# A change to a kernel

A Trainium2 kernel in Tile. Each change is traced through the code before it is run; then its result is given, and at the end why.

## The inputs

From the reference program:

~~~python
D_MODEL = 2048
BATCH = 1
SEQ = 256
DEPTH = 1
PLE_DIM = 256
D_FF = ((8 * D_MODEL // 3 + 255) // 256) * 256
MIX_WIDTH = D_MODEL
GDN_HEAD_DIM = 128
GDN_WIDTH = MIX_WIDTH // 2
GDN_HEADS = GDN_WIDTH // GDN_HEAD_DIM
SSM_HEAD_DIM = 64
SSM_WIDTH = MIX_WIDTH - GDN_WIDTH
SSM_HEADS = SSM_WIDTH // SSM_HEAD_DIM
SSM_GROUPS = 2
SSM_STATE = 128
CONV_K = 4
CHUNK = 64
EPS = 1e-6
GDN_QKV_DIM = 3 * GDN_WIDTH
SSM_XBC_DIM = SSM_WIDTH + 2 * SSM_GROUPS * SSM_STATE
IN_SIZES = (GDN_QKV_DIM, GDN_WIDTH, GDN_HEADS, GDN_HEADS, SSM_WIDTH, SSM_XBC_DIM, SSM_HEADS)
IN_DIM = sum(IN_SIZES)
IN_SPLITS = tuple(int(s) for s in np.cumsum(IN_SIZES)[:-1])
kernel_name = 'hybrid_gdn_ssd_macaron_block'
~~~

The reference program's inputs, by name, type and shape:

~~~text
x: float32 [1, 256, 2048]
p: float32 [1, 1, 256, 256]
ffn1_norm: float32 [1, 2048]
ffn1_w_gate: float32 [1, 2048, 5632]
ffn1_w_up: float32 [1, 2048, 5632]
ffn1_w_down: float32 [1, 5632, 2048]
mix_norm: float32 [1, 2048]
w_in: float32 [1, 2048, 6688]
gdn_conv_w: float32 [1, 4, 3072]
gdn_a_log: float32 [1, 8]
gdn_dt_bias: float32 [1, 8]
gdn_out_norm: float32 [1, 128]
ssm_conv_w: float32 [1, 4, 1536]
ssm_conv_b: float32 [1, 1536]
ssm_a_log: float32 [1, 16]
ssm_dt_bias: float32 [1, 16]
ssm_d: float32 [1, 16]
ssm_out_norm: float32 [1, 1024]
w_out: float32 [1, 2048, 2048]
ffn2_norm: float32 [1, 2048]
ffn2_w_gate: float32 [1, 2048, 5632]
ffn2_w_up: float32 [1, 2048, 5632]
ffn2_w_down: float32 [1, 5632, 2048]
ple_norm: float32 [1, 2048]
ple_w_gate: float32 [1, 2048, 2048]
ple_w_proj: float32 [1, 256, 2048]
ple_post_norm: float32 [1, 2048]
final_norm: float32 [2048]
~~~

## The kernel

This version passes the check below. Parts that the changes do not touch are left out, as marked.

~~~python
from contextlib import ExitStack
import numpy as np
import concourse.bass as bass
import concourse.tile as tile
from concourse import mybir
from concourse._compat import with_exitstack
F32 = mybir.dt.float32
F32R = mybir.dt.float32r
AF = mybir.ActivationFunctionType
ALU = mybir.AluOpType
PSUM = bass.MemoryType.PSUM
P = 128
PIECE = 1024
T = 256
D = 2048
KD = D // P
F = 5632
NF = F // P
HF = NF // 2
# ... lines 20 to 22 left out
EPS = 1e-6
BIG = -1e30
PARAMS = [
    ("ffn1", 16), ("mix", 16), ("ffn2", 16), ("ple", 16), ("post", 16), ("final", 16),
    ("gconv", 96), ("sconv", 48), ("sbias", 12), ("snorm", 8), ("gnorm", 1), ("sd", 8),
# ... lines 28 to 30 left out
_o = 0
for _n, _c in PARAMS:
# ... lines 33 to 47 stand in the diff
    nc = tc.nc
    act, dve, pool, pe = nc.scalar, nc.vector, nc.gpsimd, nc.tensor
    cp = ctx.enter_context(tc.tile_pool(name="cp", bufs=1))
    rawp = ctx.enter_context(tc.tile_pool(name="rawp", bufs=3))
    hip = ctx.enter_context(tc.tile_pool(name="hip", bufs=4))
# ... lines 53 to 60 stand in the diff
    part = cp.tile([P, NPAR], F32, name="part")
    cont = cp.tile([P, NCON], F32, name="cont")
    ones = cp.tile([P, P], F32, name="ones")
# ... lines 64 to 85 stand in the diff
        hi = hip.tile([P, PIECE], F32R, tag="hi", name="hi")[:, :n]
        lo = lop.tile([P, PIECE], F32R, tag="lo", name="lo")[:, :n]
        act.copy(hi, src)
        dve.tensor_tensor(out=lo, in0=src, in1=hi.bitcast(F32), op=ALU.subtract)
        return hi.rearrange("p (k m) -> p k m", m=P), lo.rearrange("p (k m) -> p k m", m=P)
    def chain(ps, hi, lo, ah, al, ks, first=True, last=True):
        for i, (w, k) in enumerate(ks):
# ... lines 93 to 109 stand in the diff
        act.activation(xh[:, k, :], hT[:, k, :], AF.Copy, scale=w)
        dve.scalar_tensor_tensor(out=xl[:, k, :], in0=hT[:, k, :], scalar=w, in1=xh[:, k, :].bitcast(F32),
                                 op0=ALU.mult, op1=ALU.subtract)
    def sumsq(acc, src, first):
        if first:
            act.activation(acc, src, AF.Square)
            return
        sq = tp.tile([P, 2, T], F32, tag="sq", name="sq", bufs=1)
        act.activation(sq, src, AF.Square)
        pool.tensor_tensor(out=acc, in0=acc, in1=sq, op=ALU.add)
    def rsq(m, n, name):
        y = small.tile([P, n], F32, tag=f"rsq{n}", name=name)
        pool.tensor_tensor(out=y, in0=m, in1=mhalf[:, :n], op=ALU.pow)
        t = small.tile([P, n], F32, tag=f"rsqt{n}", name=name + "t")
        dve.tensor_tensor(out=t, in0=y, in1=y, op=ALU.mult)
        dve.scalar_tensor_tensor(out=t, in0=t, scalar=-0.5, in1=m, op0=ALU.mult, op1=ALU.mult)
        dve.scalar_tensor_tensor(out=y, in0=t, scalar=1.5, in1=y, op0=ALU.add, op1=ALU.mult)
# ... lines 127 to 169 stand in the diff
                    act.activation(s, t, AF.Silu)
                    dve.tensor_tensor(out=s, in0=u, in1=s, op=ALU.mult)
                    act.copy(hh[:, f:f + 2, :], s)
                    dve.tensor_tensor(out=hl[:, f:f + 2, :], in0=s, in1=hh[:, f:f + 2, :].bitcast(F32),
                                      op=ALU.subtract)
                for o in range(0, KD, 2):
                    ps = mm_bank("d")
                    for j in range(2):
                        product(ps[:, j, :], [wd[half, o + j, q] for q in range(2)], hh, hl, list(range(HF)))
                    t = ft.tile([P, 2, T], F32, tag="t", name="t")
                    dve.tensor_tensor(out=t, in0=ps, in1=over(rh, 2), op=ALU.mult)
                    dve.tensor_tensor(out=hT[:, o:o + 2, :], in0=hT[:, o:o + 2, :], in1=t, op=ALU.add)
                    if half == 1:
                        split_x(o, next_name)
                        split_x(o + 1, next_name)
                        sumsq(new, hT[:, o:o + 2, :], o == 0)
        return new
    acc = new_acc()
    for k in range(KD):
# ... lines 189 to 202 stand in the diff
        dve.tensor_scalar(gcw, pv("gconv").rearrange("p (t k) -> p t k", k=4), 0.5, None, op0=ALU.mult)
        scw = mp.tile([P, 12, 4], F32, name="scw")
        dve.tensor_scalar(scw, pv("sconv").rearrange("p (t k) -> p t k", k=4), 0.5, None, op0=ALU.mult)
        scb = mp.tile([P, 12], F32, name="scb")
        dve.tensor_scalar(scb, pv("sbias"), 0.5, None, op0=ALU.mult)
        raw = load(wnar)
        ps = mm_bank("nar")
        for k in range(0, KD, 8):
# ... lines 211 to 218 left out
        sT = tp.tile([P, 2, T], F32, tag="sq", name="sT", bufs=1)[0:32, 0, :]
        dve.tensor_tensor(out=sT, in0=ps[0:32, 0, :], in1=r[0:32, :], op=ALU.mult)
        ps = mx_bank("scp")
# ... lines 222 to 225 left out
        sp = mp.tile([P, 2, 24], F32, name="sp")
# ... lines 227 to 231 left out
        act.activation(s1, s1, AF.Exp, scale=-1.0)
# ... lines 233 to 237 left out
        for n in (15, 13, 11, 9, 7, 5, 3):
            dve.scalar_tensor_tensor(out=s3, in0=s3, scalar=2.0 / n, in1=s2, op0=ALU.add, op1=ALU.mult)
        dve.scalar_tensor_tensor(out=s3, in0=s3, scalar=2.0, in1=s1, op0=ALU.add, op1=ALU.mult)
        dve.scalar_tensor_tensor(out=sp, in0=sp, scalar=0.0, in1=s3, op0=ALU.max, op1=ALU.add)
# ... lines 242 to 283 stand in the diff
                else:
                    act.activation(u[:, j, :], cin[:, j, 0:T], AF.Identity, bias=cb[:, j:j + 1],
                                   scale=cw[:, j, 0:1])
# ... lines 287 to 298 stand in the diff
            return t
# ... lines 300 to 423 stand in the diff
            dve.tensor_tensor(out=rq2, in0=rq2, in1=so, op=ALU.mult)
            dve.tensor_scalar(rq2, rq2, EPS, None, op0=ALU.add)
            ro = rsq(rq2, 4, "ro")
# ... lines 427 to 471 stand in the diff
                    pe.transpose(ps[:, (2 * c + j) * P:(2 * c + j + 1) * P], XS[:, j, c * P:(c + 1) * P], ident)
            xd = m2.tile([P, 2, 4, 64], F32, tag="xd", name="xd", bufs=1)
            for c in range(2):
                dve.tensor_tensor(out=xd[:, c], in0=ps[:, c * T:(c + 1) * T].rearrange("p (h v) -> p h v", h=4),
                                  in1=dt[:, c, h0:h0 + 4].unsqueeze(2).to_broadcast([P, 4, 64]), op=ALU.mult)
# ... lines 477 to 507 stand in the diff
            dve.tensor_tensor(out=er, in0=ps[:, 0:T].rearrange("p (j l) -> p j l", j=2), in1=er, op=ALU.mult)
            for j in range(2):
                t = 2 * i + j
# ... lines 511 to 538 stand in the diff
            ps = mm_bank("wo")
            for j in range(2):
                product(ps[:, j, :], [wout[o + j]], oh, ol, order)
            dve.tensor_tensor(out=hT[:, o:o + 2, :], in0=hT[:, o:o + 2, :], in1=ps, op=ALU.add)
# ... lines 543 to 559 stand in the diff
            for o in range(0, 8, 2):
                if o % 4 == 0:
                    hi, lo = split(raw[:, o * 2 * P:(o + 4) * 2 * P])
                ps = mm_bank("pj")
                for j in range(2):
                    chain(ps[:, j, :], hi, lo, ph, pl, [(2 * (o % 4 + j) + k, k) for k in range(2)])
# ... lines 566 to 596 stand in the diff
    return np.ascontiguousarray(a[tiles]).reshape(len(tiles), P, k)
def _down(w):
    a = w.reshape(2, 2, QF, P, KD, P).transpose(0, 4, 1, 3, 2, 5)
    return np.ascontiguousarray(a).reshape(2, KD, 2, P, QF * P)
def _up(g, u):
    both = np.stack([_columns(g, list(range(NF))), _columns(u, list(range(NF)))], axis=1)
# ... lines 603 to 605 left out
def kernel(**inputs):
# ... lines 607 to 612 left out
    gdn = []
# ... lines 614 to 651 left out
    for name, arr in arrays.items():
        arr = np.ascontiguousarray(arr)
        feeds[f"in_{name}"] = arr
        args.append(nc.dram_tensor(f"in_{name}", arr.shape, mybir.dt.from_np(arr.dtype), kind="ExternalInput").ap())
    args.append(nc.dram_tensor("out_T", (P, KD, T), F32, kind="ExternalOutput").ap())
# ... lines 657 to 661 left out
~~~

## The check

Each version is built for the chip and then run in the instruction-level simulator with its race detector on. The run must end, and the outputs must be finite and agree with the reference within bounds. A version can fail by a data race, a semaphore race, a deadlock, NaN or inf, wrong values, a read of memory that it has not written, or a refusal by the build. The simulator fills memory that was never written with NaN and refuses most reads of bytes that still belong to an earlier tile. Tile gives a tile its slot at its first write; tiles of one tag take their slots in the order in which the code first writes them, while other ready work may be reordered; a deadlock over slots is found when the kernel is built. The race detector takes semaphore waits and drains, with what follows from them, as order. Queue order serves between TensorE's matmuls and transposes, except in the row-tile case below; on another engine it does not order a compute instruction's write after an earlier compute instruction's read, whatever the distance. It also counts as data races, when nothing orders them, two engines on one PSUM bank and 32-partition quadrant, reads included; two matmuls from different row tiles of one tiling mode into one bank and quadrant; and two Pool instructions in which different Q7 cores both read or both write the same 16 partitions, the cores being counted from each operand's start partition. A wait on an engine's compute instruction covers its earlier compute instructions. Most reads of SBUF or PSUM bytes last written under another tensor's name are refused, padding included.

## Change 1, to the kernel above

~~~diff
--- before.py
+++ after.py
@@ -33,15 +33,18 @@
     POFF[_n] = (_o, _c)
     _o += _c
 NPAR = _o
-LEVELS = [1, 2, 4, 8, 16, 32, 64]
-NCON = P * (3 + len(LEVELS) + 1)
+BS = 16
+LEVELS = [16, 32, 64]
+WAIT = 6
+NCON = P * (3 + len(LEVELS))
+PER = BS * P + BS
+NSC = 4 * (P // BS) * PER
 def constant_pack():
     i = np.arange(P)
     r, c = i[:, None], i[None, :]
     parts = [r == c, r <= c, np.where(r <= c, 0.0, BIG)]
     for s in LEVELS:
         parts.append((r // (2 * s) == c // (2 * s)) & ((r // s) % 2 == 1) & ((c // s) % 2 == 0))
-    parts.append(parts[3].T)
     return np.concatenate([np.asarray(a, np.float32) for a in parts], axis=1)
 @with_exitstack
 def tile_hybrid_block(ctx, tc, xT, pT, con, par, wgu1, wd1, wnar, win, wout, wgu2, wd2, wproj, wple, outT):
@@ -53,8 +56,8 @@
     lop = ctx.enter_context(tc.tile_pool(name="lop", bufs=4))
     small = ctx.enter_context(tc.tile_pool(name="small", bufs=2))
     tp = ctx.enter_context(tc.tile_pool(name="tp", bufs=2))
-    psm = ctx.enter_context(tc.tile_pool(name="psm", bufs=5, space=PSUM))
-    psx = ctx.enter_context(tc.tile_pool(name="psx", bufs=3, space=PSUM))
+    psm = ctx.enter_context(tc.tile_pool(name="psm", bufs=4, space=PSUM))
+    psx = ctx.enter_context(tc.tile_pool(name="psx", bufs=4, space=PSUM))
     hT = cp.tile([P, KD, T], F32, name="hT")
     xh = cp.tile([P, KD, T], F32R, name="xh")
     xl = cp.tile([P, KD, T], F32R, name="xl")
@@ -64,22 +67,18 @@
     pool.memset(ones, 1.0)
     ident, upper, cmask = (cont[:, i * P:(i + 1) * P] for i in range(3))
     lmask = {s: cont[:, (3 + i) * P:(4 + i) * P] for i, s in enumerate(LEVELS)}
-    lmask_t = cont[:, (3 + len(LEVELS)) * P:(4 + len(LEVELS)) * P]
     def pv(name):
         o, c = POFF[name]
         return part[:, o:o + c]
     def over(ap, n):
-        return ap.unsqueeze(1).to_broadcast([P, n, ap.shape[-1]])
+        return ap.unsqueeze(1).to_broadcast([ap.shape[0], n, ap.shape[-1]])
     def mm_bank(name):
         return psm.tile([P, 2, T], F32, tag="mm", name=name)
     def mx_bank(name):
         return psx.tile([P, 512], F32, tag="mx", name=name)
-    def load(src, pieces=1):
-        n = src.shape[-1]
+    def load(src):
         raw = rawp.tile([P, 2048], F32, tag="raw", name="raw")
-        st = n // pieces
-        for i in range(pieces):
-            nc.sync.dma_start(raw[:, i * st:(i + 1) * st], src[:, i * st:(i + 1) * st])
+        nc.sync.dma_start(raw[:, :src.shape[-1]], src)
         return raw
     def split(src):
         n = src.shape[-1]
@@ -93,17 +92,25 @@
             pe.matmul(ps, hi[:, w, :], ah[:, k, :], start=first and i == 0, stop=False)
             pe.matmul(ps, hi[:, w, :], al[:, k, :], start=False, stop=False)
             pe.matmul(ps, lo[:, w, :], ah[:, k, :], start=False, stop=last and i == len(ks) - 1)
-    def product(ps, srcs, ah, al, ks, pieces=1):
+    def product(ps, srcs, ah, al, ks, step=PIECE // P):
         done, total = 0, len(ks)
         for src in srcs:
-            raw = load(src, pieces)
-            n = src.shape[-1] // P
-            st = PIECE // P
-            for w in range(0, n, st):
-                m = min(st, n - w)
+            raw = first.pop() if first else load(src)
+            n = total // len(srcs)
+            for w in range(0, n, step):
+                m = min(step, n - w)
                 hi, lo = split(raw[:, w * P:(w + m) * P])
                 chain(ps, hi, lo, ah, al, [(i, ks[done + i]) for i in range(m)], done == 0, done + m == total)
                 done += m
+                tick()
+    side = []
+    def tick():
+        for g in list(side):
+            if next(g, g) is g:
+                side.remove(g)
+    def drain(gens):
+        while any(g in side for g in gens):
+            tick()
     full = list(range(KD))
     def split_x(k, wname):
         w = pv(wname)[:, k:k + 1]
@@ -127,43 +134,48 @@
         return y
     mhalf = cp.tile([P, 16], F32, name="mhalf")
     pool.memset(mhalf, -0.5)
-    def token_rstd(acc, width, name):
-        ps = mx_bank(name + "ps")
-        for c in range(2):
-            for j in range(2):
-                pe.matmul(ps[:, c:c + 1], acc[:, j, c * P:(c + 1) * P], ones[:, 0:1], start=j == 0, stop=j == 1)
+    def row_rstd(squares, width, name):
         m = small.tile([P, 2], F32, tag="rm", name=name + "m")
-        dve.tensor_scalar(m, ps[:, 0:2], 1.0 / width, EPS, op0=ALU.mult, op1=ALU.add)
-        return rsq(m, 2, name)
-    def row_rstd(acc, width, name):
-        y = token_rstd(acc, width, name)
+        banks = [mx_bank(f"{name}{c}") for c in range(2)]
+        for i, sq in enumerate(squares):
+            for c, ps in enumerate(banks):
+                pe.matmul(ps[:, 0:1], sq[:, c * P:(c + 1) * P], ones[:, 0:1], start=i == 0,
+                          stop=i == len(squares) - 1)
+        for c, ps in enumerate(banks):
+            dve.tensor_scalar(m[:, c:c + 1], ps[:, 0:1], 1.0 / width, EPS, op0=ALU.mult, op1=ALU.add)
+        y = rsq(m, 2, name)
         ps = mx_bank(name + "row")
         for c in range(2):
             pe.matmul(ps[:, c * P:(c + 1) * P], y[:, c:c + 1].to_broadcast([P, P]), ident, start=True, stop=True)
         return ps[:, :T]
+    def halves(acc):
+        return [acc[:, 0, :], acc[:, 1, :]]
     def new_acc():
         return tp.tile([P, 2, T], F32, tag="acc", name="acc")
     nc.scalar.dma_start(part, par)
+    nc.scalar.dma_start(cont[:, :P], con[:, :P])
+    raw = rawp.tile([P, 2048], F32, tag="raw", name="raw")
     for k in range(0, KD, 4):
-        nc.gpsimd.dma_start(hT[:, k:k + 4, :], xT[:, k:k + 4, :])
-    nc.scalar.dma_start(cont, con)
-    def ffn(wgu, wd, wname, acc, next_name, first_pieces=1):
+        nc.sync.dma_start(hT[:, k:k + 4, :], xT[:, k:k + 4, :])
+        nc.sync.dma_start(raw[:, k * P:(k + 4) * P], wgu1[0, 0, :, k * P:(k + 4) * P])
+    first = [raw]
+    def ffn(wgu, wd, acc, next_name):
         with tc.tile_pool(name="hid", bufs=1) as hp, tc.tile_pool(name="ft", bufs=2) as ft:
             hh = hp.tile([P, HF, T], F32R, name="hh")
             hl = hp.tile([P, HF, T], F32R, name="hl")
             r = hp.tile([P, T], F32, name="r")
             rh = hp.tile([P, T], F32, name="rh")
-            row = row_rstd(acc, D, "ffn")
-            dve.tensor_copy(r, row)
-            act.mul(rh, row, 0.5)
             new = new_acc()
             for half in range(2):
                 for f in range(0, HF, 2):
                     g, u = mm_bank("g"), mm_bank("u")
                     for j in range(2):
                         for b, ps in ((0, g), (1, u)):
-                            product(ps[:, j, :], [wgu[half * HF + f + j, b]], xh, xl, full, first_pieces)
-                            first_pieces = 1
+                            product(ps[:, j, :], [wgu[half * HF + f + j, b]], xh, xl, full, 4 if first else 8)
+                    if half == 0 and f == 0:
+                        row = row_rstd(halves(acc), D, "ffn")
+                        dve.tensor_copy(r, row)
+                        act.mul(rh, row, 0.5)
                     t = ft.tile([P, 2, T], F32, tag="t", name="t")
                     s = ft.tile([P, 2, T], F32, tag="s", name="s")
                     dve.tensor_tensor(out=t, in0=g, in1=over(r, 2), op=ALU.mult)
@@ -189,14 +201,16 @@
         split_x(k, "ffn1")
         if k % 2:
             sumsq(acc, hT[:, k - 1:k + 1, :], k == 1)
-    acc = ffn(wgu1, wd1, "ffn1", acc, "mix", 4)
+    acc = ffn(wgu1, wd1, acc, "mix")
+    nc.gpsimd.dma_start(cont[:, P:], con[:, P:])
     with ExitStack() as mix:
         mp = mix.enter_context(tc.tile_pool(name="mp", bufs=1))
         m2 = mix.enter_context(tc.tile_pool(name="m2", bufs=2))
         oT = mp.tile([P, GH, T], F32, name="oT")
+        yT = mp.tile([P, 8, T], F32, name="yT")
         r = mp.tile([P, T], F32, name="r")
         rh = mp.tile([P, T], F32, name="rh")
-        row = row_rstd(acc, D, "mix")
+        row = row_rstd(halves(acc), D, "mix")
         dve.tensor_copy(r, row)
         act.mul(rh, row, 0.5)
         gcw = mp.tile([P, 24, 4], F32, name="gcw")
@@ -242,42 +256,43 @@
         dt = sp[:, :, 8:24]
         ea = mp.tile([P, 24], F32, name="ea")
         act.activation(ea, pv("alog"), AF.Exp)
-        gl = mp.tile([P, 2, 24], F32, name="gl")
-        dve.scalar_tensor_tensor(out=gl, in0=sp, scalar=-1.0, in1=over(ea, 2), op0=ALU.mult, op1=ALU.mult)
+        gl = mp.tile([P, 2, 32], F32, name="gl")
+        pool.memset(gl[:, :, 24:32], 0.0)
+        dve.scalar_tensor_tensor(out=gl[:, :, 0:24], in0=sp, scalar=-1.0, in1=over(ea, 2), op0=ALU.mult, op1=ALU.mult)
         beta = mp.tile([P, 2, GH], F32, name="beta")
         act.activation(beta, sc[:, :, 24:32], AF.Exp, scale=-1.0)
         dve.tensor_scalar(beta, beta, 1.0, None, op0=ALU.add)
         dve.reciprocal(beta, beta)
         ps = mx_bank("gcp")
-        pe.matmul(ps[:, 0:48], upper, gl.rearrange("p c n -> p (c n)"), start=True, stop=True)
-        pe.matmul(ps[:, 48:72], ones, gl[:, 0, :], start=True, stop=True)
+        pe.matmul(ps[:, 0:64], upper, gl.rearrange("p c n -> p (c n)"), start=True, stop=True)
+        pe.matmul(ps[:, 64:88], ones, gl[:, 0, 0:24], start=True, stop=True)
         gc = mp.tile([P, 2, 24], F32, name="gc")
-        dve.tensor_copy(gc, ps[:, 0:48].rearrange("p (c n) -> p c n", c=2))
+        dve.tensor_copy(gc, ps[:, 0:64].rearrange("p (c n) -> p c n", c=2)[:, :, 0:24])
         ngc = mp.tile([P, 2, 24], F32, name="ngc")
         dve.tensor_scalar(ngc, gc, -1.0, None, op0=ALU.mult)
+        ps = mx_bank("gct")
+        pe.matmul(ps[0:64, 0:P], gl.rearrange("p c n -> p (c n)"), upper, start=True, stop=True)
+        gct = m2.tile([64, P], F32, tag="gct", name="gct", bufs=1)
+        dve.tensor_copy(gct, ps[0:64, 0:P])
+        rows = tc.dram_tile([2, 32, P], F32, name="rows")
+        nc.gpsimd.dma_start(rows.rearrange("c n i -> (c n) i"), gct)
         egc = mp.tile([P, GH], F32, name="egc")
         act.activation(egc, gc[:, 1, 0:GH], AF.Exp)
         negc = mp.tile([P, GH], F32, name="negc")
         dve.tensor_scalar(negc, egc, -1.0, None, op0=ALU.mult)
         dte = mp.tile([P, 24], F32, name="dte")
-        dve.tensor_tensor(out=dte, in0=ps[:, 48:72], in1=gc[:, 0, :], op=ALU.subtract)
+        dve.tensor_tensor(out=dte, in0=ps[:, 64:88], in1=gc[:, 0, :], op=ALU.subtract)
         act.activation(dte, dte, AF.Exp)
-        cins = []
-        for i in range(2):
-            t = mp.tile([P, 2, T + 3], F32, name=f"cin{i}")
-            pool.memset(t[:, :, 0:3], 0.0)
-            cins.append(t)
-        turn = [0]
+        cin = mp.tile([P, 2, T + 3], F32, name="cin")
+        pool.memset(cin[:, :, 0:3], 0.0)
         def project(w0):
             ps = mm_bank("p")
             for j in range(2):
                 product(ps[:, j, :], [win[w0 + j]], xh, xl, full)
             return ps
         def conv_silu(ps, cw, cb, outs):
-            cin = cins[turn[0] % 2]
-            turn[0] += 1
             dve.tensor_tensor(out=cin[:, :, 3:], in0=ps, in1=over(r, 2), op=ALU.mult)
-            u = m2.tile([P, 2, T], F32, tag="u", name="u")
+            u = m2.tile([P, 2, T], F32, tag="u", name="u", bufs=1)
             for j in range(2):
                 if cb is None:
                     act.activation(u[:, j, :], cin[:, j, 0:T], AF.Copy, scale=cw[:, j, 0:1])
@@ -287,12 +302,12 @@
                 for k in range(1, 4):
                     dve.scalar_tensor_tensor(out=u[:, j, :], in0=cin[:, j, k:k + T], scalar=cw[:, j, k:k + 1],
                                              in1=u[:, j, :], op0=ALU.mult, op1=ALU.add)
-            th = m2.tile([P, 2, T], F32, tag="th", name="th")
+            th = m2.tile([P, 2, T], F32, tag="th", name="th", bufs=1)
             act.activation(th, u, AF.Tanh)
             dve.scalar_tensor_tensor(out=outs, in0=th, scalar=1.0, in1=u, op0=ALU.add, op1=ALU.mult)
         def silu_gate(ps):
-            t = m2.tile([P, 2, T], F32, tag="u", name="zt")
-            th = m2.tile([P, 2, T], F32, tag="th", name="zth")
+            t = m2.tile([P, 2, T], F32, tag="u", name="zt", bufs=1)
+            th = m2.tile([P, 2, T], F32, tag="th", name="zth", bufs=1)
             dve.tensor_tensor(out=t, in0=ps, in1=over(rh, 2), op=ALU.mult)
             act.activation(th, t, AF.Tanh)
             dve.scalar_tensor_tensor(out=t, in0=th, scalar=1.0, in1=t, op0=ALU.add, op1=ALU.mult)
@@ -300,124 +315,154 @@
         def split_o(k, src, n):
             act.copy(oh[:, k:k + n, :], src)
             dve.tensor_tensor(out=ol[:, k:k + n, :], in0=src, in1=oh[:, k:k + n, :].bitcast(F32), op=ALU.subtract)
-        def decay(cols, c, name):
-            ps = mx_bank(name)
-            n = len(cols)
-            for m, (cc, col) in enumerate(cols):
-                pe.matmul(ps[:, m * P:(m + 1) * P], gl[:, cc, col:col + 1].to_broadcast([P, P]), upper,
-                          start=True, stop=True)
-            d = m2.tile([P, n, P], F32, tag="dec", name=name + "d")
-            dve.tensor_tensor(out=d, in0=ps.rearrange("p (n i) -> p n i", i=P), in1=over(cmask, n), op=ALU.add)
-            for m, (cc, col) in enumerate(cols):
-                act.activation(d[:, m, :], d[:, m, :], AF.Exp, bias=ngc[:, cc, col:col + 1])
+        def decay(src, c, name):
+            d = m2.tile([P, 4, P], F32, tag="dec", name=name)
+            nc.gpsimd.dma_start(d.rearrange("p (c n) i -> p c n i", c=src.shape[0]),
+                                src.unsqueeze(0).to_broadcast([P, *src.shape]))
+            pool.tensor_tensor(out=d, in0=d, in1=over(cmask, 4), op=ALU.add)
+            for m in range(4):
+                act.activation(d[:, m, :], d[:, m, :], AF.Exp, bias=c[m])
             return d
+        blocks = [[tc.dram_tile([NSC], F32, name=f"blk{n}{i}") for n in "lxy"] for i in range(2)]
+        def whole(t):
+            return t.rearrange("(m x) -> m x", x=NSC // 4)[:, 0:P * P].rearrange("m (p f) -> p m f", f=P)
+        def diagonal(t):
+            return t.rearrange("(b x) -> b x", x=PER)[:, :BS * P].rearrange("b (i s) -> b i s", s=P)[:, :, 0:BS]
+        zero = m2.tile([P, 4, P], F32, tag="dec", name="zero")
+        pool.memset(zero, 0.0)
+        for bl in blocks:
+            for t in bl[1:]:
+                nc.gpsimd.dma_start(whole(t), zero)
+        NB = 4 * (P // BS)
         def gdn_pair(i, KQ, V):
             h0 = 2 * i
             mats = [(c, hh) for c in range(2) for hh in range(2)]
             tok = [slice(c * P, (c + 1) * P) for c in range(2)]
-            ps = mx_bank("ss")
-            for kq in range(2):
-                sq = m2.tile([P, 2, T], F32, tag="th", name="ksq")
-                act.activation(sq, KQ[:, :, kq, :], AF.Square)
-                for m, (c, hh) in enumerate(mats):
-                    pe.matmul(ps[:, kq * 4 + m:kq * 4 + m + 1], sq[:, hh, tok[c]], ones[:, 0:1],
-                              start=True, stop=True)
+            d = decay(rows[:, h0:h0 + 2, :], [ngc[:, c, h0 + hh:h0 + hh + 1] for c, hh in mats], "gd")
+            sq = tp.tile([P, 2, T], F32, tag="sq", name="ksq", bufs=1)
+            act.activation(sq, KQ[:, :, 1, :], AF.Square)
+            yield
             ss = g2.tile([P, 8], F32, tag="ss", name="ss")
-            dve.tensor_scalar(ss, ps[:, 0:8], EPS, None, op0=ALU.add)
-            rs = rsq(ss, 8, "rs")
-            irk = g2.tile([P, 4], F32, tag="irk", name="irk")
-            dve.tensor_tensor(out=irk, in0=ss[:, 0:4], in1=rs[:, 0:4], op=ALU.mult)
-            rq = g2.tile([P, 4], F32, tag="rq", name="rq")
-            dve.tensor_scalar(rq, rs[:, 4:8], float(P) ** -0.5, None, op0=ALU.mult)
-            c1 = g2.tile([P, 4], F32, tag="c1", name="c1")
-            dve.tensor_tensor(out=c1, in0=rs[:, 0:4], in1=rs[:, 0:4], op=ALU.mult)
-            dve.tensor_tensor(out=c1.rearrange("p (c h) -> p c h", c=2), in0=c1.rearrange("p (c h) -> p c h", c=2),
-                              in1=beta[:, :, h0:h0 + 2], op=ALU.mult)
-            kdw = g2.tile([P, 2], F32, tag="kdw", name="kdw")
-            dve.tensor_tensor(out=kdw, in0=c1[:, 0:2], in1=dte[:, h0:h0 + 2], op=ALU.mult)
-            d = decay([(c, h0 + hh) for c, hh in mats], None, "gd")
-            LA = g2.tile([P, 4, 2, P], F32, tag="LA", name="LA")
+            kk = []
             for c in range(2):
                 ps = mx_bank("kk")
                 for hh in range(2):
                     pe.matmul(ps[:, hh * T:(hh + 1) * T], KQ[:, hh, 0, tok[c]], KQ[:, hh, :, tok[c]],
                               start=True, stop=True)
+                kk.append(ps)
                 for hh in range(2):
                     m = 2 * c + hh
-                    dve.scalar_tensor_tensor(
-                        out=LA[:, m, :, :], in0=ps[:, hh * T:(hh + 1) * T].rearrange("p (a i) -> p a i", a=2),
-                        scalar=c1[:, m:m + 1], in1=over(d[:, m, :], 2), op0=ALU.mult, op1=ALU.mult)
-            X = g2.tile([P, 4, P], F32, tag="X", name="X")
-            Y = g2.tile([P, 4, P], F32, tag="Y", name="Y")
-            Q = g2.tile([P, 4, P], F32, tag="Q", name="Q")
-            def four(lhs, rhs, name):
-                ps = mx_bank(name)
-                for m in range(4):
-                    pe.matmul(ps[:, m * P:(m + 1) * P], lhs[:, m, :], rhs[:, m, :], start=True, stop=True)
-                return ps.rearrange("p (m i) -> p m i", i=P)
+                    junk = g2.tile([P, P], F32, tag="junk", name="junk")
+                    dve.scalar_tensor_tensor(out=junk, in0=ps[:, hh * T:hh * T + P], scalar=1.0, in1=ident,
+                                             op0=ALU.mult, op1=ALU.mult, accum_out=ss[:, m:m + 1])
+            ps = mx_bank("ss")
+            for m, (c, hh) in enumerate(mats):
+                pe.matmul(ps[:, m:m + 1], sq[:, hh, tok[c]], ones[:, 0:1], start=True, stop=True)
+            dve.tensor_copy(ss[:, 4:8], ps[:, 0:4])
+            dve.tensor_scalar(ss, ss, EPS, None, op0=ALU.add)
+            rs = rsq(ss, 8, "rs")
+            c1 = g2.tile([P, 4], F32, tag="c1", name="c1")
+            dve.tensor_tensor(out=c1, in0=rs[:, 0:4], in1=rs[:, 0:4], op=ALU.mult)
+            dve.tensor_tensor(out=c1.rearrange("p (c h) -> p c h", c=2), in0=c1.rearrange("p (c h) -> p c h", c=2),
+                              in1=beta[:, :, h0:h0 + 2], op=ALU.mult)
+            LA = g2.tile([P, 4, 2, P], F32, tag="LA", name="LA")
+            for m, (c, hh) in enumerate(mats):
+                dve.scalar_tensor_tensor(
+                    out=LA[:, m, :, :], in0=kk[c][:, hh * T:(hh + 1) * T].rearrange("p (a i) -> p a i", a=2),
+                    scalar=c1[:, m:m + 1], in1=over(d[:, m, :], 2), op0=ALU.mult, op1=ALU.mult)
             LT = LA[:, :, 0, :]
-            dve.tensor_tensor(out=Y, in0=LT, in1=over(lmask_t, 4), op=ALU.mult)
-            dve.tensor_tensor(out=Y, in0=over(ident, 4), in1=Y, op=ALU.subtract)
-            ps = four(LT, over(ident, 4), "i1")
-            dve.tensor_tensor(out=Q, in0=ps, in1=over(lmask[1], 4), op=ALU.mult)
-            dve.tensor_tensor(out=X, in0=over(ident, 4), in1=Q, op=ALU.subtract)
-            for s in LEVELS[1:]:
-                ps = four(LT, X, f"ip{s}")
-                dve.tensor_tensor(out=Q, in0=ps, in1=over(lmask[s], 4), op=ALU.mult)
-                if s != LEVELS[-1]:
-                    ps = four(Y, Q, f"ix{s}")
-                    dve.tensor_tensor(out=X, in0=X, in1=ps, op=ALU.subtract)
-                ps = four(Q, Y, f"iy{s}")
-                dve.tensor_tensor(out=Y, in0=Y, in1=ps, op=ALU.subtract)
+            irk = g2.tile([P, 4], F32, tag="irk", name="irk")
+            dve.tensor_tensor(out=irk, in0=ss[:, 0:4], in1=rs[:, 0:4], op=ALU.mult)
+            rq = g2.tile([P, 4], F32, tag="rq", name="rq")
+            dve.tensor_scalar(rq, rs[:, 4:8], float(P) ** -0.5, None, op0=ALU.mult)
+            kdw = g2.tile([P, 2], F32, tag="kdw", name="kdw")
+            dve.tensor_tensor(out=kdw, in0=c1[:, 0:2], in1=dte[:, h0:h0 + 2], op=ALU.mult)
+            yield
+            bl, bx, by = blocks[i % 2]
+            nc.gpsimd.dma_start(whole(bl), LT)
+            Lb = g2.tile([NB, BS, BS], F32, tag="Lb", name="Lb", bufs=1)
+            Xb = g2.tile([NB, BS, BS], F32, tag="Xb", name="Xb", bufs=1)
+            Yb = g2.tile([NB, BS, BS], F32, tag="Yb", name="Yb", bufs=1)
+            tb = g2.tile([NB, BS * BS // 4], F32, tag="tb", name="tb", bufs=1)
+            nc.gpsimd.dma_start(Lb, diagonal(bl))
+            pool.memset(Xb, 0.0)
+            pool.memset(Xb.rearrange("p i c -> p (i c)")[:, 0:BS * BS:BS + 1], 1.0)
+            for j in range(BS - 1):
+                n = BS - 1 - j
+                t = tb[:, :n * (j + 1)].rearrange("p (n c) -> p n c", c=j + 1)
+                dve.tensor_tensor(out=t, in0=Lb[:, j, j + 1:].unsqueeze(2).to_broadcast([NB, n, j + 1]),
+                                  in1=over(Xb[:, j, 0:j + 1], n), op=ALU.mult)
+                dve.tensor_tensor(out=Xb[:, j + 1:, 0:j + 1], in0=Xb[:, j + 1:, 0:j + 1], in1=t, op=ALU.subtract)
+            dve.tensor_copy(Yb, Xb.rearrange("p i c -> p c i"))
+            nc.gpsimd.dma_start(diagonal(bx), Xb)
+            nc.gpsimd.dma_start(diagonal(by), Yb)
+            X = g2.tile([P, 4, P], F32, tag="X", name="X", bufs=1)
+            Y = g2.tile([P, 4, P], F32, tag="Y", name="Y", bufs=1)
+            nc.gpsimd.dma_start(X, whole(bx))
+            nc.gpsimd.dma_start(Y, whole(by))
             ps = mx_bank("vt")
             for m, (c, hh) in enumerate(mats):
                 pe.transpose(ps[:, m * P:(m + 1) * P], V[:, hh, tok[c]], ident)
             xv = g2.tile([P, 4, P], F32, tag="xv", name="xv")
             for m in range(4):
                 act.mul(xv[:, m, :], ps[:, m * P:(m + 1) * P], irk[:, m:m + 1])
+            yield
             ps = mx_bank("kt")
             for hh in range(2):
                 pe.transpose(ps[:, hh * P:(hh + 1) * P], KQ[:, hh, 0, tok[0]], ident)
-            kd = g2.tile([P, 2, P], F32, tag="kd", name="kd", bufs=1)
+            kd = g2.tile([P, 2, P], F32, tag="kd", name="kd")
             for hh in range(2):
                 act.mul(kd[:, hh, :], ps[:, hh * P:(hh + 1) * P], kdw[:, hh:hh + 1])
-            y = xv
+            for _ in range(WAIT):
+                yield
+            def four(lhs, rhs, name):
+                ps = mx_bank(name)
+                for m in range(4):
+                    pe.matmul(ps[:, m * P:(m + 1) * P], lhs[:, m, :], rhs[:, m, :], start=True, stop=True)
+                return ps.rearrange("p (m i) -> p m i", i=P)
+            Q = g2.tile([P, 4, P], F32, tag="Q", name="Q")
+            for s in LEVELS:
+                ps = four(LT, X, f"ip{s}")
+                dve.tensor_tensor(out=Q, in0=ps, in1=over(lmask[s], 4), op=ALU.mult)
+                yield
+                px = four(Y, Q, f"ix{s}") if s != LEVELS[-1] else None
+                ps = four(Q, Y, f"iy{s}")
+                if px is not None:
+                    dve.tensor_tensor(out=X, in0=X, in1=px, op=ALU.subtract)
+                dve.tensor_tensor(out=Y, in0=Y, in1=ps, op=ALU.subtract)
+                yield
+            def two(lhs, rhs, name):
+                ps = mx_bank(name)
+                for hh in range(2):
+                    pe.matmul(ps[:, hh * P:(hh + 1) * P], lhs[hh], rhs[:, hh, :], start=True, stop=True)
+                return ps[:, 0:T].rearrange("p (h v) -> p h v", h=2)
             S = g2.tile([P, 2, P], F32, tag="S", name="S", bufs=1)
+            qs = g2.tile([P, 2, P], F32, tag="qs", name="qs", bufs=1)
             o = g2.tile([P, 4, P], F32, tag="Q", name="o")
-            for c in range(2):
-                if c == 1:
-                    ps = mx_bank("st")
-                    for hh in range(2):
-                        pe.matmul(ps[:, hh * P:(hh + 1) * P], kd[:, hh, :], y[:, hh, :], start=True, stop=True)
-                    dve.tensor_copy(S, ps[:, 0:T].rearrange("p (h v) -> p h v", h=2))
-                    pk = mx_bank("ks")
-                    for hh in range(2):
-                        for kq in range(2):
-                            pe.matmul(pk[:, (2 * kq + hh) * P:(2 * kq + hh + 1) * P], KQ[:, hh, kq, tok[1]],
-                                      S[:, hh, :], start=True, stop=True)
-                    qs = g2.tile([P, 2, P], F32, tag="qs", name="qs", bufs=1)
-                    for hh in range(2):
-                        dve.scalar_tensor_tensor(out=xv[:, 2 + hh, :], in0=pk[:, hh * P:(hh + 1) * P],
-                                                 scalar=negc[:, h0 + hh:h0 + hh + 1], in1=xv[:, 2 + hh, :],
-                                                 op0=ALU.mult, op1=ALU.add)
-                        act.mul(qs[:, hh, :], pk[:, (2 + hh) * P:(3 + hh) * P], egc[:, h0 + hh:h0 + hh + 1])
-                ps = mx_bank("y")
-                for hh in range(2):
-                    pe.matmul(ps[:, hh * P:(hh + 1) * P], Y[:, 2 * c + hh, :], xv[:, 2 * c + hh, :],
-                              start=True, stop=True)
-                dve.tensor_copy(y[:, 2 * c:2 * c + 2, :], ps[:, 0:T].rearrange("p (h v) -> p h v", h=2))
-                ps = mx_bank("o")
-                for hh in range(2):
-                    pe.matmul(ps[:, hh * P:(hh + 1) * P], LA[:, 2 * c + hh, 1, :], y[:, 2 * c + hh, :],
-                              start=True, stop=True)
-                pv_ = ps[:, 0:T].rearrange("p (h v) -> p h v", h=2)
-                if c == 0:
-                    dve.tensor_copy(o[:, 0:2, :], pv_)
-                else:
-                    dve.tensor_tensor(out=o[:, 2:4, :], in0=pv_, in1=qs, op=ALU.add)
+            y0, y1 = xv[:, 0:2, :], xv[:, 2:4, :]
+            ps = two([Y[:, hh, :] for hh in range(2)], y0, "y0")
+            dve.tensor_copy(y0, ps)
+            yield
+            ps = two([kd[:, hh, :] for hh in range(2)], y0, "st")
+            dve.tensor_copy(S, ps)
+            ps = two([LA[:, hh, 1, :] for hh in range(2)], y0, "o0")
+            act.copy(o[:, 0:2, :], ps)
+            yield
+            pk = two([KQ[:, hh, 0, tok[1]] for hh in range(2)], S, "ks")
+            pq = two([KQ[:, hh, 1, tok[1]] for hh in range(2)], S, "qs")
+            for hh in range(2):
+                dve.scalar_tensor_tensor(out=y1[:, hh, :], in0=pk[:, hh, :], scalar=negc[:, h0 + hh:h0 + hh + 1],
+                                         in1=y1[:, hh, :], op0=ALU.mult, op1=ALU.add)
+                act.mul(qs[:, hh, :], pq[:, hh, :], egc[:, h0 + hh:h0 + hh + 1])
+            yield
+            ps = two([Y[:, 2 + hh, :] for hh in range(2)], y1, "y1")
+            dve.tensor_copy(y1, ps)
+            yield
+            ps = two([LA[:, 2 + hh, 1, :] for hh in range(2)], y1, "o1")
+            dve.tensor_tensor(out=o[:, 2:4, :], in0=ps, in1=qs, op=ALU.add)
             so = g2.tile([P, 4], F32, tag="so", name="so")
-            junk = g2.tile([P, P], F32, tag="junk", name="junk")
             for m in range(4):
+                junk = g2.tile([P, P], F32, tag="junk", name="junk")
                 act.activation(junk, o[:, m, :], AF.Square, accum_out=so[:, m:m + 1])
             rq2 = g2.tile([P, 4], F32, tag="rq2", name="rq2")
             dve.scalar_tensor_tensor(out=rq2, in0=rq, scalar=1.0 / P, in1=rq, op0=ALU.mult, op1=ALU.mult)
@@ -427,45 +472,54 @@
             dve.tensor_tensor(out=ro, in0=ro, in1=rq, op=ALU.mult)
             for m in range(4):
                 act.mul(o[:, m, :], o[:, m, :], ro[:, m:m + 1])
+            yield
+            yield
             ps = mx_bank("ot")
             for m, (c, hh) in enumerate(mats):
                 pe.transpose(ps[:, hh * T + c * P:hh * T + (c + 1) * P], o[:, m, :], ident)
             act.copy(oT[:, h0:h0 + 2, :], ps.rearrange("p (h t) -> p h t", h=2))
         gdn_pool = ExitStack()
         g2 = gdn_pool.enter_context(tc.tile_pool(name="g2", bufs=2))
+        gdn = []
         for i in range(4):
-            KQ = g2.tile([P, 2, 2, T], F32, tag="KQ", name="KQ")
+            KQ = g2.tile([P, 2, 2, T], F32, tag="KQ", name="KQ", bufs=3)
             V = g2.tile([P, 2, T], F32, tag="V", name="V", bufs=1)
             for which in range(3):
-                ps = project(6 * i + 2 * which)
-                dst = V if which == 2 else KQ[:, :, which, :]
                 j = 6 * i + 2 * which
-                conv_silu(ps, gcw[:, j:j + 2, :], None, dst)
-            gdn_pair(i, KQ, V)
-        gdn_pool.close()
-        op = mix.enter_context(tc.tile_pool(name="op", bufs=1))
-        oh = op.tile([P, 16, T], F32R, name="oh")
-        ol = op.tile([P, 16, T], F32R, name="ol")
-        yT = op.tile([P, 8, T], F32, name="yT")
+                conv_silu(project(j), gcw[:, j:j + 2, :], None, V if which == 2 else KQ[:, :, which, :])
+            gdn.append(gdn_pair(i, KQ, V))
+            side.append(gdn[-1])
         BC = mp.tile([P, 2, 2, T], F32, name="BC")
         for which in range(2):
             ps = project(24 + 2 * which)
             conv_silu(ps, scw[:, 2 * which:2 * which + 2, :], scb[:, 2 * which:2 * which + 2], BC[:, which, :, :])
-        ps = mx_bank("cb")
-        for c in range(2):
+        CB = mp.tile([P, 4, P], F32, name="CB")
+        Bt = mp.tile([P, 2, P], F32, name="Bt")
+        def ssd_start():
+            yield
+            ps = mx_bank("cb")
+            for c in range(2):
+                for g in range(2):
+                    pe.matmul(ps[:, (2 * c + g) * P:(2 * c + g + 1) * P], BC[:, 0, g, c * P:(c + 1) * P],
+                              BC[:, 1, g, c * P:(c + 1) * P], start=True, stop=True)
+            dve.tensor_copy(CB, ps.rearrange("p (n i) -> p n i", i=P))
+            ps = mx_bank("bt")
             for g in range(2):
-                pe.matmul(ps[:, (2 * c + g) * P:(2 * c + g + 1) * P], BC[:, 0, g, c * P:(c + 1) * P],
-                          BC[:, 1, g, c * P:(c + 1) * P], start=True, stop=True)
-        CB = mp.tile([P, 4, P], F32, name="CB")
-        dve.tensor_copy(CB, ps.rearrange("p (n i) -> p n i", i=P))
-        ps = mx_bank("bt")
-        for g in range(2):
-            pe.transpose(ps[:, g * P:(g + 1) * P], BC[:, 0, g, 0:P], ident)
-        Bt = mp.tile([P, 2, P], F32, name="Bt")
-        act.copy(Bt, ps[:, 0:T].rearrange("p (g n) -> p g n", g=2))
+                pe.transpose(ps[:, g * P:(g + 1) * P], BC[:, 0, g, 0:P], ident)
+            act.copy(Bt, ps[:, 0:T].rearrange("p (g n) -> p g n", g=2))
+        side.append(ssd_start())
         def ssd_quad(i, XS):
             g = i // 2
             h0 = 4 * i
+            ds = [decay(rows[c:c + 1, 8 + h0:12 + h0, :], [ngc[:, c, 8 + h0 + n:9 + h0 + n] for n in range(4)], "sd")
+                  for c in range(2)]
+            er = m2.tile([P, 2, P], F32, tag="er", name="er", bufs=1)
+            for hh in range(2):
+                nc.gpsimd.dma_start(er[64 * hh:64 * hh + 64],
+                                    rows[1, 8 + h0:12 + h0, :].rearrange("(j h) l -> h j l", h=2)[hh:hh + 1]
+                                    .to_broadcast([64, 2, P]))
+            act.activation(er, er, AF.Exp)
+            yield
             ps = mx_bank("xt")
             for c in range(2):
                 for j in range(2):
@@ -477,31 +531,20 @@
             xe = m2.tile([P, 4, 64], F32, tag="xe", name="xe", bufs=1)
             dve.tensor_tensor(out=xe, in0=xd[:, 0],
                               in1=dte[:, 8 + h0:12 + h0].unsqueeze(2).to_broadcast([P, 4, 64]), op=ALU.mult)
-            Ws = []
             for c in range(2):
-                d = decay([(c, 8 + h0 + n) for n in range(4)], c, "sd")
-                W = m2.tile([P, 4, P], F32, tag="W", name="W")
-                dve.tensor_tensor(out=W, in0=d, in1=over(CB[:, 2 * c + g, :], 4), op=ALU.mult)
-                Ws.append(W)
+                dve.tensor_tensor(out=ds[c], in0=ds[c], in1=over(CB[:, 2 * c + g, :], 4), op=ALU.mult)
+            yield
+            ps = mx_bank("ss0")
+            pe.matmul(ps[:, 0:T], Bt[:, g, :], xe.rearrange("p h v -> p (h v)"), start=True, stop=True)
+            St = m2.tile([P, 2, P], F32, tag="St", name="St", bufs=1)
+            act.copy(St, ps[:, 0:T].rearrange("p (j v) -> p j v", j=2))
+            yield
             py = mx_bank("py")
             for j in range(2):
                 for hh in range(2):
                     for c in range(2):
                         pe.matmul(py[hh * 64:(hh + 1) * 64, j * T + c * P:j * T + (c + 1) * P],
-                                  xd[:, c, 2 * j + hh, :], Ws[c][:, 2 * j + hh, :], start=True, stop=True)
-            ps = mx_bank("ss0")
-            pe.matmul(ps[:, 0:T], Bt[:, g, :], xe.rearrange("p h v -> p (h v)"), start=True, stop=True)
-            St = m2.tile([P, 2, P], F32, tag="St", name="St", bufs=1)
-            act.copy(St, ps[:, 0:T].rearrange("p (j v) -> p j v", j=2))
-            glx = m2.tile([P, 4, 64], F32, tag="glx", name="glx", bufs=1)
-            pool.tensor_copy(glx, gl[:, 1, 8 + h0:12 + h0].unsqueeze(2).to_broadcast([P, 4, 64]))
-            ps = mx_bank("er")
-            for j in range(2):
-                pe.matmul(ps[:, j * P:(j + 1) * P],
-                          glx[:, 2 * j:2 * j + 2, :].rearrange("p h v -> p (h v)"), upper,
-                          start=True, stop=True)
-            er = m2.tile([P, 2, P], F32, tag="er", name="er", bufs=1)
-            act.activation(er, ps[:, 0:T].rearrange("p (j l) -> p j l", j=2), AF.Exp)
+                                  xd[:, c, 2 * j + hh, :], ds[c][:, 2 * j + hh, :], start=True, stop=True)
             ps = mx_bank("yo")
             for j in range(2):
                 pe.matmul(ps[:, j * P:(j + 1) * P], St[:, j, :], BC[:, 1, g, P:T], start=True, stop=True)
@@ -511,28 +554,41 @@
                 dve.scalar_tensor_tensor(out=yT[:, t, :], in0=XS[:, j, :], scalar=pv("sd")[:, t:t + 1],
                                          in1=py[:, j * T:(j + 1) * T], op0=ALU.mult, op1=ALU.add)
             dve.tensor_tensor(out=yT[:, 2 * i:2 * i + 2, P:T], in0=yT[:, 2 * i:2 * i + 2, P:T], in1=er, op=ALU.add)
+        ssd = []
         for i in range(4):
             XS = m2.tile([P, 2, T], F32, tag="XS", name="XS")
-            ps = project(28 + 2 * i)
-            conv_silu(ps, scw[:, 4 + 2 * i:6 + 2 * i, :], scb[:, 4 + 2 * i:6 + 2 * i], XS)
-            ssd_quad(i, XS)
-        for g in range(2):
-            sacc = new_acc()
-            for i in (2 * g, 2 * g + 1):
-                z = silu_gate(project(36 + 2 * i))
-                dve.tensor_tensor(out=yT[:, 2 * i:2 * i + 2, :], in0=yT[:, 2 * i:2 * i + 2, :], in1=z, op=ALU.mult)
-                sumsq(sacc, yT[:, 2 * i:2 * i + 2, :], i == 2 * g)
-            row = row_rstd(sacc, 512, "sn")
+            conv_silu(project(28 + 2 * i), scw[:, 4 + 2 * i:6 + 2 * i, :], scb[:, 4 + 2 * i:6 + 2 * i], XS)
+            ssd.append(ssd_quad(i, XS))
+            side.append(ssd[-1])
+        def group_norm(g, sacc):
+            yield
+            row = row_rstd(halves(sacc), 512, "sn")
             for t in range(4 * g, 4 * g + 4):
                 dve.scalar_tensor_tensor(out=yT[:, t, :], in0=yT[:, t, :], scalar=pv("snorm")[:, t:t + 1],
                                          in1=row, op0=ALU.mult, op1=ALU.mult)
             for t in range(4 * g, 4 * g + 4, 2):
                 split_o(8 + t, yT[:, t:t + 2, :], 2)
+        op = None
+        for g in range(2):
+            sacc = new_acc()
+            for i in (2 * g, 2 * g + 1):
+                z = silu_gate(project(36 + 2 * i))
+                drain([ssd[i]])
+                dve.tensor_tensor(out=yT[:, 2 * i:2 * i + 2, :], in0=yT[:, 2 * i:2 * i + 2, :], in1=z, op=ALU.mult)
+                sumsq(sacc, yT[:, 2 * i:2 * i + 2, :], i == 2 * g)
+            if op is None:
+                drain(gdn)
+                gdn_pool.close()
+                op = mix.enter_context(tc.tile_pool(name="op", bufs=1))
+                oh = op.tile([P, 16, T], F32R, name="oh")
+                ol = op.tile([P, 16, T], F32R, name="ol")
+            side.append(group_norm(g, sacc))
         for i in range(4):
             z = silu_gate(project(44 + 2 * i))
             dve.scalar_tensor_tensor(out=z, in0=oT[:, 2 * i:2 * i + 2, :], scalar=pv("gnorm"), in1=z,
                                      op0=ALU.mult, op1=ALU.mult)
             split_o(2 * i, z, 2)
+        drain(list(side))
         acc = new_acc()
         order = list(range(8, 16)) + list(range(8))
         for o in range(0, KD, 2):
@@ -543,17 +599,15 @@
             split_x(o, "ffn2")
             split_x(o + 1, "ffn2")
             sumsq(acc, hT[:, o:o + 2, :], o == 0)
-    acc = ffn(wgu2, wd2, "ffn2", acc, "ple")
-    with ExitStack() as fin:
-        fp = fin.enter_context(tc.tile_pool(name="fp", bufs=1))
-        f2 = fin.enter_context(tc.tile_pool(name="f2", bufs=2))
-        praw = fp.tile([P, 2, T], F32, name="praw")
-        nc.gpsimd.dma_start(praw, pT)
-        ph = fp.tile([P, 2, T], F32R, name="ph")
-        pl = fp.tile([P, 2, T], F32R, name="pl")
-        act.copy(ph, praw)
-        dve.tensor_tensor(out=pl, in0=praw, in1=ph.bitcast(F32), op=ALU.subtract)
-        pp = fp.tile([P, KD, T], F32, name="pp")
+    fp = ctx.enter_context(tc.tile_pool(name="fp", bufs=1))
+    praw = fp.tile([P, 2, T], F32, name="praw")
+    nc.gpsimd.dma_start(praw, pT)
+    ph = fp.tile([P, 2, T], F32R, name="ph")
+    pl = fp.tile([P, 2, T], F32R, name="pl")
+    act.copy(ph, praw)
+    dve.tensor_tensor(out=pl, in0=praw, in1=ph.bitcast(F32), op=ALU.subtract)
+    pp = fp.tile([P, KD, T], F32, name="pp")
+    def embed():
         pacc = new_acc()
         for b in range(2):
             raw = load(wproj[b])
@@ -566,31 +620,45 @@
                 t = 8 * b + o
                 act.copy(pp[:, t:t + 2, :], ps)
                 sumsq(pacc, pp[:, t:t + 2, :], t == 0)
+        return pacc
+    pacc = embed()
+    acc = ffn(wgu2, wd2, acc, "ple")
+    rp = fp.tile([P, T], F32, name="rp")
+    act.mul(rp, row_rstd(halves(pacc), D, "post"), 0.5)
+    for k in range(KD):
+        dve.scalar_tensor_tensor(out=pp[:, k, :], in0=pp[:, k, :], scalar=pv("post")[:, k:k + 1], in1=rp,
+                                 op0=ALU.mult, op1=ALU.mult)
+    with tc.tile_pool(name="f2", bufs=2) as f2:
         rh = fp.tile([P, T], F32, name="rh")
-        act.mul(rh, row_rstd(acc, D, "ple"), 0.5)
-        rp = fp.tile([P, T], F32, name="rp")
-        act.mul(rp, row_rstd(pacc, D, "post"), 0.5)
-        for k in range(KD):
-            dve.scalar_tensor_tensor(out=pp[:, k, :], in0=pp[:, k, :], scalar=pv("post")[:, k:k + 1], in1=rp,
-                                     op0=ALU.mult, op1=ALU.mult)
-        acc = new_acc()
+        new = new_acc()
+        squares = halves(new)
         for o in range(0, KD, 2):
-            ps = mm_bank("pg")
+            last = o == KD - 2
+            pair = [mm_bank("pg") for _ in range(2)] if last else [mm_bank("pg")] * 2
             for j in range(2):
-                product(ps[:, j, :], [wple[o + j]], xh, xl, full)
-            t = f2.tile([P, 2, T], F32, tag="t", name="t")
-            dve.tensor_tensor(out=t, in0=ps, in1=over(rh, 2), op=ALU.mult)
-            act.activation(t, t, AF.Tanh)
-            dve.scalar_tensor_tensor(out=t, in0=t, scalar=1.0, in1=pp[:, o:o + 2, :], op0=ALU.add, op1=ALU.mult)
-            h = hT[:, o:o + 2, :]
-            dve.tensor_tensor(out=h, in0=h, in1=t, op=ALU.add)
-            sumsq(acc, h, o == 0)
-            for k in (o, o + 1):
-                act.mul(pp[:, k, :], hT[:, k, :], pv("final")[:, k:k + 1])
-        row = row_rstd(acc, D, "final")
-        for k in range(0, KD, 4):
-            dve.tensor_tensor(out=pp[:, k:k + 4, :], in0=pp[:, k:k + 4, :], in1=over(row, 4), op=ALU.mult)
-            nc.sync.dma_start(outT[:, k:k + 4, :], pp[:, k:k + 4, :])
+                product(pair[j][:, j, :], [wple[o + j]], xh, xl, full)
+            if o == 0:
+                act.mul(rh, row_rstd(halves(acc), D, "ple"), 0.5)
+            for j, n in ((0, 1), (1, 1)) if last else ((0, 2),):
+                t = f2.tile([P, 2, T], F32, tag="t", name="t")[:, :n, :]
+                dve.tensor_tensor(out=t, in0=pair[j][:, j:j + n, :], in1=over(rh, n), op=ALU.mult)
+                act.activation(t, t, AF.Tanh)
+                dve.scalar_tensor_tensor(out=t, in0=t, scalar=1.0, in1=pp[:, o + j:o + j + n, :],
+                                         op0=ALU.add, op1=ALU.mult)
+                h = hT[:, o + j:o + j + n, :]
+                dve.tensor_tensor(out=h, in0=h, in1=t, op=ALU.add)
+                if last:
+                    sq = f2.tile([P, T], F32, tag="sql", name="sql")
+                    act.activation(sq, h[:, 0, :], AF.Square)
+                    squares.append(sq)
+                else:
+                    sumsq(new, h, o == 0)
+                for k in range(o + j, o + j + n):
+                    act.mul(pp[:, k, :], hT[:, k, :], pv("final")[:, k:k + 1])
+        row = row_rstd(squares, D, "final")
+        for k, n in ((0, 2), (2, 2), (4, 4), (8, 4), (12, 4)):
+            dve.tensor_tensor(out=pp[:, k:k + n, :], in0=pp[:, k:k + n, :], in1=over(row, n), op=ALU.mult)
+            nc.sync.dma_start(outT[:, k:k + n, :], pp[:, k:k + n, :])
 def _columns(w, tiles):
     k, m = w.shape
     a = w.reshape(k // P, P, m // P, P).transpose(2, 1, 0, 3)
~~~

### Trace

1. Hunks in order.
   - Constants: `LEVELS=[16,32,64]`, `NCON`=6*128=768, `PER`=2064, `NSC`=66048; the transposed mask goes.
   - Pools: psm 5 to 4 banks, psx 3 to 4.
   - `over`, `load`, `product`: partition count from the operand, no pieces, `first` list, `tick()`.
   - `row_rstd`: two mx banks plus a row bank; input DMAs move queues.
   - `ffn`: norm row after the first products.
   - mix head: `gl` widened to 32 columns, banks "gcp" and "gct", DRAM tile `rows`, one `cin`.
   - `u` and `th` at bufs=1; `decay` by DMA; DRAM `blocks`.
   - `gdn_pair` becomes a generator with a block inverse.
   - `ssd_quad`, `ssd_start`, `group_norm` become generators; `op` pool later; `yT` moves to mp.
   - Tail: `fp` pool earlier, `embed` before ffn2, last pair split over two banks.

2. Constants. `constant_pack` yields 3+3 parts of 128 columns, 768, equal to `NCON`. `cont[:, :P]` (ident) loads first and the rest after ffn1, which uses ident only. Closes.

3. `product`. The first call pops the preloaded raw, wgu1[0,0], with step 4: w=0,4,8,12. Later calls take step 8. For the down product, `n`=22//2=11, so m=8 then 3. `first` is the closure list; `chain` has its own parameter. Closes.

4. Are block addresses right? Block b=8m+k starts at 2064b = 16512m + k*(16*128+16), which is row 16k, column 16k of matrix m. The last block, k=7, ends at 14448+1920+16=16384, inside the matrix. `tb` needs (15-j)(j+1) elements, at most 64 at j=7, and has 64. `Lb[:, j, j+1:]` holds L[i,j] for i>j, so the loop is forward substitution. `whole(bx)` and `whole(by)` get zeros first, and later pairs rewrite diagonals only. Closes.

5. Slots under interleaving. A project gives 4 ticks, so consecutive pairs start 12 ticks apart; a pair takes 22. KQ's last read is at tick 18 and three slots hold it. X's last read is tick 14, the next pair's X is written at tick 15.
   Y has bufs=1: the next pair's `dma_start(Y, whole(by))` stands at tick 15, while the older pair reads Y at ticks 16 and 19. Does that cycle? The new Y is consumed first at the new pair's second level step, tick 23, because of `WAIT = 6`. Nothing before tick 19 in the older pair depends on the new Y, and no Pool work is needed for the older "y1" matmul. The DMA merely waits. Closes.

6. The `acc` tag with two slots: mix acc, pacc, ffn2 new. Mix acc is read in ffn2 at half 0, f 0; ffn2 new is first written in half 1. Closes. `dec`, two slots: an `ssd_quad` takes four ticks, exactly the next project, so two decays are live at most. `er`, `xd`, `XS` follow the same spacing.

7. Space in the mix. Base about 118.0 kB; mp about 30304 B with the left-out small tiles estimated; m2 17920 B; g2 43712 B; together about 209970 B against about 212800 B. The earlier version with its op pool of 40960 B, larger m2 and larger cont comes to about 212.4 kB and builds. So this total is no larger. PSUM: 4+4 banks of 2 KiB is 8.

8. mx banks. `gdn_pair` holds two "kk" banks and "ss" at once, three of four; `row_rstd` holds up to two. None is held over a yield. Closes.

9. `rows`. `gl` columns 24:32 are memset, 0:24 written, so `gl` as lhsT gives 64 output partitions, and `gct` [64,128] goes to `rows`. Slices up to 8+h0+4=24 at i=3 stay inside 32. Closes.

10. The "gcp" bank, traced by name. Written:
    `pe.matmul(ps[:, 0:64], upper, ...)` and `pe.matmul(ps[:, 64:88], ones, gl[:, 0, 0:24], ...)`.
    The second holds the chunk-0 totals in all 128 partitions. Then `dve.tensor_copy(gc, ps[:, 0:64]...)`. Next the diff has `ps = mx_bank("gct")` and `pe.matmul(ps[0:64, 0:P], gl..., upper, ...)`, copied to `gct`. After that comes
    `dve.tensor_tensor(out=dte, in0=ps[:, 64:88], in1=gc[:, 0, :], op=ALU.subtract)`.
    Which bank does this `ps` name? No line between rebinds it, so it names "gct".

11. What lies there? "gct" has one write: partitions 0 to 63, columns 0 to 127. The read takes partitions 0 to 127, columns 64 to 87. For partitions 64 to 127 nobody wrote these bytes under "gct". The matmul does not fill them: the Trainium skill's PSUM page says a matmul sets written-bits per quadrant but leaves data alone on partitions it does not produce, and M=64 covers only the first two quadrants anyway. The totals in "gcp" are never read.

12. Could an earlier write make the read legal? Counting mx tiles in the printed order gives ffn0, ffn1, ffnrow, mix0, mix1, mixrow, scp, gcp, gct. On a rotating choice of four, "gct" takes the bank of ffn0 and mix1, which wrote only column 0. Any other slot would hold another tile's bytes. Either way the read touches memory never written or another tile's data. In partitions 0 to 63 it would also take cumulative sums at positions 64 to 87 for the wrong meaning.

13. Remaining places, briefly. `pair[j][:, j, :]` in the last output pair is read only where written. `squares` holds four written operands. The generators' `oh` and `ol` exist before `group_norm` runs. No other fault appears.

14. Forecast: the `dte` read is certain on every schedule, sits early in the mix, and precedes all use of the new generators. It should be met as a read of unwritten or foreign PSUM bytes; NaN or wrong decay factors would be the consequence behind it.

Verdict before the run: it reads memory that it has not written, or goes out of bounds (chance of passing: 3 in 100).

### Result

The version read memory that it had not written, or went out of bounds.

~~~text
RuntimeError: Attempt to read data for psum tensor gct_8509 (id: 70) accessed memory that's partially uninitialized
~~~

## Trying a fix

Steps 10 and 11 found this fault. The message names psum tensor gct_8509, the bank bound by `ps = mx_bank("gct")`; the `dte` read takes its columns 64:88. A repair can give gct its own name, leaving `ps` on "gcp", whose totals `dte` needs.

~~~diff
--- before.py
+++ after.py
@@ -271,8 +271,8 @@
         ngc = mp.tile([P, 2, 24], F32, name="ngc")
         dve.tensor_scalar(ngc, gc, -1.0, None, op0=ALU.mult)
-        ps = mx_bank("gct")
-        pe.matmul(ps[0:64, 0:P], gl.rearrange("p c n -> p (c n)"), upper, start=True, stop=True)
+        pt = mx_bank("gct")
+        pe.matmul(pt[0:64, 0:P], gl.rearrange("p c n -> p (c n)"), upper, start=True, stop=True)
         gct = m2.tile([64, P], F32, tag="gct", name="gct", bufs=1)
-        dve.tensor_copy(gct, ps[0:64, 0:P])
+        dve.tensor_copy(gct, pt[0:64, 0:P])
         rows = tc.dram_tile([2, 32, P], F32, name="rows")
         nc.gpsimd.dma_start(rows.rearrange("c n i -> (c n) i"), gct)
~~~

With `pt` on "gct", `dte` reads columns 64:88 of "gcp", written in all 128 partitions by the `ones` matmul. "gcp" lives a little longer beside "gct": two of four mx banks, so slots suffice. No space is added. The run had already passed the build, so the remaining risk lies in a later race or wrong value in the DMA-fed decays, block inverse or generators, which the first fault hid. Their indices and spacing agree on recount. Chance of passing: 87 in 100.

The patched version passed the check.

The run confirms that `dte` took the wrong bank and that no further fault shows in the check; the patched version was not run on a chip. The patch cures the fault and adds no order beyond the real dependency. It gives up no part of the change, but holds "gcp" until the `dte` read, beside "gct". Another place to mend is the position of the `dte` read, which could stand before `ps = mx_bank("gct")`.

## Why change 1 failed

The rule has two sources: a read through a reused Python name goes to the tile bound last, which comes from the code, and PSUM never written under that tile is refused, which comes from the message. Before the change no rebinding stood between the totals' matmul and the `dte` read.

A chip would be harmed too (not run). By the Trainium skill's PSUM page a matmul leaves data alone on partitions it does not produce, so `dte` would take old contents there, and in partitions 0 to 63 it would take cumulative sums instead of totals.

The trace in hindsight. The forecast was right. Steps 10 and 11 decided it, and both hold. The tick counts (22 per pair, 4 per project) and the block address 14448+1920+16 = 16384 recount.

Step 12 left open whether the bytes were unwritten or another tile's; the message says uninitialized. Its slot rotation assumes that no left-out line takes an mx bank. Step 7 estimated left-out tiles. The patched version keeps the slots, space and generators that steps 4 to 9 cleared, and it passed as a whole, which bears them out for the check without testing any of them alone. The trace named no second fault, and the run showed none.

To carry over. When a change inserts a tile that rebinds a reused variable such as `ps`, follow every later read of that variable and check that it still names the bank, partitions and columns that were written.
